# A change to a kernel

A Trainium2 kernel in Tile. Each change is traced through the code before it is run; then its result is given, and at the end why.

## The inputs

From the reference program:

~~~python
D_MODEL = 1024
BATCH = 1
SEQ = 512
DEPTH = 2
HEAD_DIM = 64
HG_HEADS = 4
HG_WIDTH = HG_HEADS * HEAD_DIM
HG_CHUNK = 64
ATT_HEADS = 8
ATT_KV_HEADS = 2
ATT_WIDTH = ATT_HEADS * HEAD_DIM
ATT_KV_WIDTH = ATT_KV_HEADS * HEAD_DIM
WINDOW = 128
ROPE_THETA = 10000.0
SG_GROUPS = 4
SG_WIDTH = SG_GROUPS * HEAD_DIM
SG_CHUNK = 128
MIX_WIDTH = HG_WIDTH + ATT_WIDTH + SG_WIDTH
IN_SPLITS = (HG_WIDTH, HG_WIDTH, HG_WIDTH, HG_WIDTH,
             ATT_WIDTH, ATT_KV_WIDTH, ATT_KV_WIDTH,
             SG_WIDTH, SG_WIDTH)
IN_WIDTH = sum(IN_SPLITS)
D_FF = 2816
PLE_DIM = 256
N_NORMS = 8
EPS = 1e-6
MASK_VALUE = -1e30
LB_FLOOR = 1e-30
kernel_name = "hybrid_hgrn2_swa_sink_sgu_macaron"
_drawn_inputs = setup_inputs
def setup_inputs(seed: int = 0) -> dict:
    key = jax.random.key(seed)
    ks = jax.random.split(key, 20)
    def nrm(k, shape, scale):
        return jax.random.normal(k, shape, jnp.float32) * scale
    x = nrm(ks[0], (BATCH, SEQ, D_MODEL), 1.0)
    p = nrm(ks[1], (DEPTH, BATCH, SEQ, PLE_DIM), 1.0)
    positions = (jnp.arange(SEQ, dtype=jnp.int32)[None, :]
                 + jax.random.randint(ks[2], (BATCH, 1), 0, 1024, dtype=jnp.int32))
    return {
        "x": x,
        "p": p,
        "positions": positions,
        "norm_gains": 1.0 + nrm(ks[3], (DEPTH, N_NORMS, D_MODEL), 0.05),
        "w_in": nrm(ks[4], (DEPTH, D_MODEL, IN_WIDTH), D_MODEL ** -0.5),
        "w_out": nrm(ks[5], (DEPTH, MIX_WIDTH, D_MODEL), MIX_WIDTH ** -0.5),
        "ffn1_gate_up": nrm(ks[6], (DEPTH, D_MODEL, 2 * D_FF), D_MODEL ** -0.5),
        "ffn1_down": nrm(ks[7], (DEPTH, D_FF, D_MODEL), D_FF ** -0.5),
        "ffn2_gate_up": nrm(ks[8], (DEPTH, D_MODEL, 2 * D_FF), D_MODEL ** -0.5),
        "ffn2_down": nrm(ks[9], (DEPTH, D_FF, D_MODEL), D_FF ** -0.5),
        "hgrn_lb_logits": nrm(ks[10], (DEPTH, HG_WIDTH), 0.5),
        "hgrn_norm_gain": 1.0 + nrm(ks[11], (DEPTH, HEAD_DIM), 0.05),
        "attn_sinks": nrm(ks[12], (DEPTH, ATT_HEADS), 0.5),
        "sg_ln_gain": 1.0 + nrm(ks[13], (DEPTH, SG_WIDTH), 0.05),
        "sg_spatial_w": nrm(ks[14], (DEPTH, SG_GROUPS, SG_CHUNK, SG_CHUNK), SG_CHUNK ** -0.5),
        "sg_spatial_b": 1.0 + nrm(ks[15], (DEPTH, SG_GROUPS, SG_CHUNK), 0.1),
        "ple_proj": nrm(ks[16], (DEPTH, PLE_DIM, D_MODEL), PLE_DIM ** -0.5),
        "ple_gate": nrm(ks[17], (DEPTH, D_MODEL, D_MODEL), D_MODEL ** -0.5),
    }
def setup_inputs(seed=0):
    import zlib
    import numpy as np
    out = dict(_drawn_inputs(seed))
    spreads = {}
    factors = {'attn_sinks': 7.766, 'sg_ln_gain': 3.297, 'hgrn_norm_gain': 3.585}
    for name, (base, spread) in spreads.items():
        noise = np.random.default_rng([zlib.crc32(name.encode()), seed]).standard_normal(out[name].shape)
        drawn = base * np.exp(spread * noise) if base else spread * noise
        out[name] = __import__('jax').numpy.asarray(drawn.astype(out[name].dtype))
    for name, factor in factors.items():
        out[name] = (out[name] * factor).astype(out[name].dtype)
    return out
~~~

## The kernel

This version passes the check below. Parts that the changes do not touch are left out, as marked.

~~~python
import math
from contextlib import ExitStack
import numpy as np
import concourse.bass as bass
import concourse.tile as tile
from concourse import mybir
from concourse._compat import with_exitstack
F32 = mybir.dt.float32
F32R = mybir.dt.float32r
I32 = mybir.dt.int32
U8 = mybir.dt.uint8
BF16 = mybir.dt.bfloat16
AF = mybir.ActivationFunctionType
ALU = mybir.AluOpType
AX = mybir.AxisListType
PSUM = bass.MemoryType.PSUM
P = 128
D = 1024
S = 512
NT = S // P
KD = D // P
DFF = 2816
KF = DFF // P
EPS = 1e-6
NLEV = 7
TINY = 1e-30
CUT = 2.0 ** -60
ALL = slice(None)
# ... lines 29 to 62 left out
def kernel_body(ctx: ExitStack, tc: tile.TileContext, a: dict, out: bass.AP, phases=None):
    nc = tc.nc
    seq = phases or [(l, f) for l in range(2) for f in ("ffn1", "mix", "ffn2", "ple")]
    const = ctx.enter_context(tc.tile_pool(name="const", bufs=1))
    dpool = ctx.enter_context(tc.tile_pool(name="dpool", bufs=1, space=bass.MemoryType.DRAM))
    hT_pool = ctx.enter_context(tc.tile_pool(name="hT", bufs=5))
    wpool = ctx.enter_context(tc.tile_pool(name="w", bufs=5))
    small = ctx.enter_context(tc.tile_pool(name="small", bufs=8))
    psum = ctx.enter_context(tc.tile_pool(name="psum", bufs=2, space=PSUM))
    bpool = ctx.enter_context(tc.tile_pool(name="boundary", bufs=1))
    upool = ctx.enter_context(tc.tile_pool(name="tiles", bufs=1))
    U_BUFS = {"l": 25, "t": 9, "r": 5, "h": 8}
    def ctile(name, shape, dt=F32, bufs=1):
        return const.tile(shape, dt, tag=name, name=name, bufs=bufs)
    PS_BUFS = {"pg": 2, "pm": 4, "pt": 2}
    def ps(name, tag):
        return psum.tile([P, 512], F32, tag=tag, name=name, bufs=PS_BUFS[tag])
    def ut(name, tag, dt=F32):
        return upool.tile([P, 512], dt, tag=tag, name=name, bufs=U_BUFS[tag])
    def bt(name):
        return ut(name, "r")
    def sm(name, w=1, tag="n"):
        return small.tile([P, 8], F32, tag="sm" + tag, name=name)[:, :w]
    def load_const(name, src, shape=None, dt=F32):
        t = ctile(name, shape or list(src.shape), dt)
        nc.sync.dma_start(t[:], src)
        return t
    HN = [slice(0, 512), slice(512, 1024)]
    def tsl(t):
        return slice(t * P, (t + 1) * P)
    ident = load_const("ident", a["c_ident"])
    h = [[ut("h", "h") for _ in range(2)] for _ in range(NT)]
    mhalf = ctile("mhalf", [P, 8])
    nc.vector.memset(mhalf[:], -0.5)
    WST = 2
    def split_lo(out_, in_, hi, eng=nc.vector):
        eng.tensor_tensor(out=out_, in0=in_, in1=hi.bitcast(F32), op=ALU.subtract)
    def load_w(view, k=None, utag=None, eng=nc.vector):
        st = wpool.tile([P, 1024], F32, tag="wst", name="wst", bufs=WST)
        nc.sync.dma_start(st[:].rearrange("p (a b) -> p a b", a=k) if k else st[:], view)
        if utag:
            his = [ut("uwh", utag, F32R) for _ in range(2)]
            los = [ut("uwl", utag, F32R) for _ in range(2)]
            for n in range(2):
                nc.scalar.copy(his[n][:], st[:, n * 512:(n + 1) * 512])
                split_lo(los[n][:], st[:, n * 512:(n + 1) * 512], his[n][:], eng)
            return lambda c, w=512: (his[c // 512][:, c % 512:c % 512 + w], los[c // 512][:, c % 512:c % 512 + w])
        hi = wpool.tile([P, 1024], F32R, tag="whi", name="whi")
        lo = wpool.tile([P, 1024], F32R, tag="wlo", name="wlo")
        nc.scalar.copy(hi[:], st[:])
        split_lo(lo[:], st[:], hi[:], eng)
        return lambda c, w=512: (hi[:, c:c + w], lo[:, c:c + w])
    def pow_mhalf(v, w=1, tag="n"):
        r = sm("r", w, tag)
        nc.gpsimd.tensor_tensor(out=r, in0=v, in1=mhalf[:, :w], op=ALU.pow)
        return r
    def load_gain(l, i):
        g = []
        for n in range(2):
            g.append(bpool.tile([P, 512], F32, tag="gain", name=f"gain{l}{i}{n}", bufs=4))
            nc.sync.dma_start(g[n][:], a["norm_gains"][l, i:i + 1, HN[n]].to_broadcast([P, 512]))
        return g
    def post_tile(t, parts, g, scale):
        sums = sm("ssq", 2)
        tmp = [bt("tmp") for _ in range(2)]
        v = sm("v")
        for n in range(2):
            nc.scalar.activation(tmp[n][:], parts[n], AF.Square, scale=1.0 / 32, accum_out=sums[:, n:n + 1])
            if n:
                nc.vector.tensor_scalar(out=v, in0=sums[:, 0:1], scalar1=sums[:, 1:2], scalar2=EPS, op0=ALU.add, op1=ALU.add)
            nc.vector.scalar_tensor_tensor(out=tmp[n][:], in0=parts[n], scalar=scale, in1=g[n][:],
                                           op0=ALU.mult, op1=ALU.mult)
        r = pow_mhalf(v)
        for n in range(2):
            nc.vector.scalar_tensor_tensor(out=h[t][n][:], in0=tmp[n][:], scalar=r, in1=h[t][n][:],
                                     op0=ALU.mult, op1=ALU.add)
    def big(name):
        return hT_pool.tile([P, 4, S], F32R, tag="hT", name=name)
    def new_hT(name, by_tile):
        return by_tile, [big(f"{name}{i}") for i in range(4)]
    def hT_cut(hT, q, t):
        by_tile, x = hT
        if by_tile:
            return x[t][:, q, :].rearrange("p (j s) -> p j s", j=4), x[t][:, 2 + q, :].rearrange("p (j s) -> p j s", j=4)
        return x[q][:, :, tsl(t)], x[2 + q][:, :, tsl(t)]
    def pre_tile(t, g, hT, tag="pt", later=False):
        ss = sm("ss", 2)
        hn = [bt("hn") for _ in range(2)]
        for n in range(2):
            nc.scalar.activation(hn[n][:], h[t][n][:], AF.Square, scale=1.0 / 32, accum_out=ss[:, n:n + 1])
        v = sm("v")
        nc.vector.tensor_scalar(out=v, in0=ss[:, 0:1], scalar1=ss[:, 1:2], scalar2=EPS, op0=ALU.add, op1=ALU.add)
        r = pow_mhalf(v)
        for n in range(2):
            nc.vector.scalar_tensor_tensor(out=hn[n][:], in0=h[t][n][:], scalar=r, in1=g[n][:], op0=ALU.mult, op1=ALU.mult)
        def turn(tag=tag, pin=lambda x: x):
            for q in range(2):
                pt = ps("ptr", tag)
                for j in range(4):
                    pin(nc.tensor.transpose(pt[:, j * P:(j + 1) * P], hn[q][:, j * P:(j + 1) * P], ident[:]))
                p3 = pt[:].rearrange("p (j s) -> p j s", j=4)
                hi, lo = hT_cut(hT, q, t)
                nc.scalar.copy(hi, p3)
                nc.vector.tensor_tensor(out=lo, in0=p3, in1=hi.bitcast(F32), op=ALU.subtract)
        if later:
            return turn
        turn()
    def split_ps(pt, name, tag):
        hi, lo = ut(name + "h", tag, F32R), ut(name + "l", tag, F32R)
        nc.scalar.copy(hi[:], pt)
        nc.vector.tensor_tensor(out=lo[:], in0=pt, in1=hi[:].bitcast(F32), op=ALU.subtract)
        return hi, lo
    def mm3(acc, lhs, rhs, first, last, pin=lambda x: x):
        (lh, ll), (rh, rl) = lhs, rhs
        pin(nc.tensor.matmul(acc, lh, rh, start=first, stop=False))
        pin(nc.tensor.matmul(acc, lh, rl, start=False, stop=False))
        pin(nc.tensor.matmul(acc, ll, rh, start=False, stop=last))
    def mm1(acc, lhs, rhs, x, first, last):
        nc.tensor.matmul(acc, lhs[x == 2], rhs[x == 1], start=first, stop=last)
    def cut(pair, sl):
        return pair[0][:, sl], pair[1][:, sl]
    def hT_k(hT, k, tok):
        by_tile, x = hT
        if by_tile:
            t, c = tok.start // P, slice(k % 4 * P, (k % 4 + 1) * P)
            return x[t][:, k // 4, c], x[t][:, 2 + k // 4, c]
        return x[k // 4][:, k % 4, tok], x[2 + k // 4][:, k % 4, tok]
    TAIL = 4
    chains, turns = [], {}
    def turn(t):
        if t in turns:
            turns.pop(t)()
    FT = [1, 3]
    HALVES = [slice(0, 256), slice(256, 512)]
    def ffn(l, w_gu, w_down, i, ends, hook):
        def load_gu(mp):
            w = {}
            eng = nc.gpsimd if mp == 0 and i == 0 else nc.vector
            for gu in range(2):
                for q in range(2):
                    c0 = gu * DFF + mp * 256
                    w[gu, q] = load_w(w_gu[q * 512:(q + 1) * 512, c0:c0 + 256].rearrange("(k p) c -> p k c", p=P), 4, eng=eng if gu == q == 0 else nc.vector,
                                       utag="l" if mp == 0 and gu == 0 else None)
            return w
        w = load_gu(0)
        yield
        hT = hTs[i]
        gT = [None] * KF
        turn(0)
        turn(1)
        for mp in range(KF // 2):
            parts = HALVES if mp == 0 else [slice(0, 512)]
            tags = [("pg", "pm"), ("pm", "pt")][mp % 2]
            acc = {(m, gu): ps(f"gu{m}{gu}", tags[m]) for m in range(2) for gu in range(2)}
            for tok in parts:
                for m in range(2):
                    for gu in range(2):
                        mms = [(k, x) for x in range(3) for k in range(KD)] if mp == 0 else [(k, x) for k in range(KD) for x in range(3)]
                        for k, x in mms:
                            mm1(acc[m, gu][:, tok], w[gu, k // 4]((k % 4) * 256 + m * P, P), hT_k(hT, k, tok), x,
                                (k, x) == mms[0], (k, x) == mms[-1])
                        if tok.stop == 256 and 2 * m + gu in FT:
                            turn(2 + FT.index(2 * m + gu))
                    if tok.stop == 512:
                        gT[mp * 2 + m] = ut("g", "l")
                        sg = ut("sg", "r")
                        nc.scalar.activation(sg[:], acc[m, 0][:], AF.Silu)
                        nc.vector.tensor_tensor(out=gT[mp * 2 + m][:], in0=acc[m, 1][:], in1=sg[:], op=ALU.mult)
            if mp + 1 < KF // 2:
                w = load_gu(mp + 1)
        gpost, npre = ends()
        ORD = {0: "pt", 1: "pg", 2: "pm", 3: "pm"}
        accs = {(t, n): ps(f"acc{t}{n}", ORD[t]) for t in range(NT) for n in range(2)}
        ws, gs = {}, {}
        for k in range(KF):
            if k == 4:
                hook()
            ws[k] = load_w(w_down[k * P:(k + 1) * P, :])
            gh, gl = ut("gh", "t", F32R), ut("gl", "t", F32R)
            nc.scalar.copy(gh[:], gT[k][:])
            nc.vector.tensor_tensor(out=gl[:], in0=gT[k][:], in1=gh[:].bitcast(F32), op=ALU.subtract)
            gs[k] = gh, gl
            if k < KF - TAIL:
                for t in range(NT):
                    for n in range(2):
                        mm3(accs[t, n][:], cut(gs[k], tsl(t)), ws[k](n * 512), k == 0, False)
        for t in range(NT):
            tail = [(n, k) for n in range(2) for k in range(KF - TAIL, KF)]
            for n, k in (sorted(tail, key=lambda x: x[1]) if t == NT - 1 else tail):
                mm3(accs[t, n][:], cut(gs[k], tsl(t)), ws[k](n * 512), False, k == KF - 1)
        for t in range(NT):
            chains.append((t, [accs[t, n][:] for n in range(2)], gpost, 0.5, npre))
    def ple(l, i, ends):
        wp = [load_w(a["ple_proj"][l, k * P:(k + 1) * P, :], utag="l") for k in range(2)]
        raw = [ut("praw", "r") for _ in range(2)]
        for j in range(2):
            nc.sync.dma_start(raw[j][:].rearrange("p (t c) -> p t c", t=2),
                              a["p"][l, 0, j * 256:(j + 1) * 256, :].rearrange("(t p) c -> p t c", p=P))
        pT = []
        for k in range(2):
            pt = ps("ppT", "pm")
            for t in range(NT):
                nc.tensor.transpose(pt[:, tsl(t)], raw[t // 2][:, (t % 2) * 256 + k * P:(t % 2) * 256 + (k + 1) * P], ident[:])
            pT.append(split_ps(pt[:], "pT", "t"))
        wg = [load_w(a["ple_gate"][l, k * P:(k + 1) * P, :], utag="l" if k < 3 else None) for k in range(KD)]
        yield
        hT = hTs[i]
        gpost, npre = ends()
        nturns = {}
        PT = [8, 3, 7, 11]
        for t in range(NT):
            pj = [ps("pj", "pm") for n in range(2)]
            gt = [ps("gate", "pg") for n in range(2)]
            for n in range(2):
                for k in range(2):
                    mm3(pj[n][:], cut(pT[k], tsl(t)), wp[k](n * 512), k == 0, k == 1)
            ks = list(range(KD)) if t < NT - 1 else [3, 4, 5, 6, 7, 0, 1, 2]
            steps = [(n, k) for n in range(2) for k in ks]
            if t == NT - 1:
                steps = [(n, k) for k in ks[:5] for n in range(2)] + [(n, k) for n in range(2) for k in ks[5:]]
            turn(t)
            for u, (n, k) in enumerate(steps):
                mm3(gt[n][:], hT_k(hT, k, tsl(t)), wg[k](n * 512), k == ks[0], k == ks[-1])
                if u == PT[0]:
                    turn(t + 1)
                if t == NT - 1 and u in PT[1:] and nturns[PT.index(u) - 1]:
                    nturns[PT.index(u) - 1]()
            ys = []
            for n in range(2):
                y = ut("y", "t")
                nc.scalar.activation(y[:], gt[n][:], AF.Sigmoid)
                nc.vector.tensor_tensor(out=y[:], in0=pj[n][:], in1=y[:], op=ALU.mult)
                ys.append(y[:])
            if t < NT - 1:
                post_tile(t, ys, gpost, 1.0)
                nturns[t] = npre(t, later=True)
        chains.append((NT - 1, ys, gpost, 1.0, npre))
    mixers = any(f == "mix" for _, f in seq)
    C = {}
    def mix_setup():
        for n in ("hm", "band", "inv"):
            C[n] = load_const(n, a["c_" + n])
        C["lmask"] = ctile("lmask", [P, NLEV * 64], U8)
        lm = ut("lmst", "r")
        nc.sync.dma_start(lm[:, :NLEV * 64], a["c_lmask"])
        nc.vector.tensor_copy(C["lmask"][:], lm[:, :NLEV * 64])
        C["spans"] = ctile("spans", [P, 8 * P], F32R)
# ... lines 310 to 354 left out
        MAGIC = 1.5 * 2 ** 23
        for nm, turn, off in (("sin", 0.0, 0.0), ("cos", 0.25, math.pi / 2)):
# ... lines 357 to 371 left out
        C["S"] = [[ctile(f"S{c}{i}", [P, P]) for i in range(2)] for c in range(2)]
# ... lines 373 to 375 left out
    def mix_params(l):
# ... lines 377 to 381 left out
        d["lng"] = ctile("lng", [P, 256])
# ... lines 383 to 385 left out
        raw = ut("sgw", "r")
# ... lines 387 to 389 left out
        pt = ps("wT", "pt")
# ... lines 391 to 395 left out
        return d
    def mix(l, i, ends, prms):
        yield from mix_body(l, i, ends, prms)
    def mix_body(l, i_, ends, prms):
        W = a["w_in"][l]
        tt, stt, ts_ = nc.vector.tensor_tensor, nc.vector.scalar_tensor_tensor, nc.vector.tensor_scalar
        act = nc.scalar.activation
        def rows_cols(c0, in_l=0):
            return [load_w(W[j * 256:(j + 1) * 256, c0:c0 + 512].rearrange("(k p) c -> p k c", p=P), 2,
                           "l" if j < in_l else None) for j in range(4)]
        def cols(c0):
            return [load_w(W[q * 512:(q + 1) * 512, c0:c0 + 256].rearrange("(k p) c -> p k c", p=P), 4) for q in range(2)]
        def tok_gemm(w, t, name):
            acc = ps(name, "pg")
            turn(t)
            for k in range(KD):
                if k == 3:
                    turn(t + 1)
                mm3(acc[:], hT_k(hT, k, tsl(t)), w[k // 2]((k % 2) * 512), k == 0, k == KD - 1)
            return acc
        def chan_gemm(w, m, name):
            acc = ps(name, "pg")
            for k in range(KD):
                mm3(acc[:], w[k // 4]((k % 4) * 256 + m * P, P), hT_k(hT, k, ALL), k == 0, k == KD - 1)
            return acc
        w = rows_cols(1792, 2)
        yield
        hT = hTs[i_]
        prm = prms[i_]
        ug = []
        for t in range(NT):
            acc = tok_gemm(w, t, "sg")
            u = ut("ug", "l")
            act(u[:], acc[:], AF.Gelu_apprx_tanh)
            st6, mv = sm("bn6", 6, "s"), sm("mv", 3, "s")
            nc.vector.bn_stats(st6, u[:, 256:])
# ... lines 432 to 435 left out
            nc.gpsimd.tensor_tensor(out=u[:, 256:], in0=u[:, 256:], in1=prm["lng"][:], op=ALU.mult)
            ug.append(u)
        pl = tc.keep_in_program_order(nc.scalar.preload_act_table_set("natural_log_exp_and_others"))
        def lact(*args, **kw):
            with tc.issue_after(pl.ins):
                act(*args, **kw)
        lbp = {k_: v_[:, 2 * l:2 * l + 2] for k_, v_ in C["lb"].items()}
        w = cols(256)
        kk, lfT = [], []
        for c in range(2):
# ... lines 446 to 458 left out
            lact(L[:], L[:], AF.Ln, bias=1.0)
            ts_(out=M[:], in0=ls[:], scalar1=sc["c"], scalar2=sc["A"], op0=ALU.add, op1=ALU.max)
            nc.vector.tensor_tensor(out=M[:], in0=M[:], in1=L[:], op=ALU.add)
            pt = ps("lfT", "pt")
            for n in range(NT):
                nc.tensor.transpose(pt[:, tsl(n)], M[:, tsl(n)], ident[:])
            lfT.append(split_ps(pt[:], "lfT", "l"))
        w = cols(0)
        qp = []
        dg, prods = [], []
        for c in range(2):
            z = chan_gemm(w, c, "zq")
            pads = [ut("qp", "l") for _ in range(2)]
            for i in range(2):
                for g in range(2):
                    act(pads[i][:, g * 256:(g + 1) * 256], z[:, i * 256:(i + 1) * 256], AF.Copy, scale=C["hm"][:, g:g + 1])
            qp.append(pads)
            prods.append(ut("qk", "t"))
            tt(out=prods[c][:], in0=z[:], in1=kk[c][:], op=ALU.mult)
        vt, gt = [ut("vt", "l") for _ in range(2)], [ut("gt", "l") for _ in range(2)]
        def gates(i):
            g, e = gt[i], ut("ge", "t")
            lact(e[:], g[:], AF.Abs)
            lact(e[:], e[:], AF.Exp, scale=-1.0)
            lact(e[:], e[:], AF.Ln, bias=1.0)
            stt(out=e[:], in0=g[:], scalar=0.0, in1=e[:], op0=ALU.min, op1=ALU.subtract)
            lact(e[:], e[:], AF.Exp)
            nc.gpsimd.tensor_tensor(out=g[:].rearrange("p (a d) -> p a d", d=64), in0=e[:].rearrange("p (a d) -> p a d", d=64),
                                    in1=prm["hgain"][:].unsqueeze(1).to_broadcast([P, 8, 64]), op=ALU.mult)
        def vtok(n):
            return vt[n // 2][:, (n % 2) * 256:(n % 2) * 256 + 256]
        oT = [dict() for _ in range(NT)]
        def sgu(n):
            pm = ps("sgm", "pt")
            for g in range(4):
                pin(nc.tensor.matmul(pm[:, g * 64:(g + 1) * 64], prm["wT"][:, tsl(g)], ug[n][:, 256 + g * 64:256 + (g + 1) * 64], start=True, stop=True))
            for g in range(4):
                gs = slice(g * 64, (g + 1) * 64)
                stt(out=ug[n][:, gs], in0=pm[:, gs], scalar=prm["sgb"][:, g:g + 1], in1=ug[n][:, gs], op0=ALU.add, op1=ALU.mult)
        def sg_out(i):
            pt = ps("sgT", "pt")
            for j in range(4):
                pin(nc.tensor.transpose(pt[:, tsl(j)], ug[2 * i + j // 2][:, tsl(j % 2)], ident[:]))
            o = split_ps(pt[:], "osg", "l")
            for j in range(4):
                oT[2 * i + j // 2][6 + j % 2] = cut(o, tsl(j))
        ogs = {}
        KENG = [nc.vector, nc.gpsimd]
        def hgrn(n, c, sh):
            TG = "th"
            E = []
# ... lines 510 to 528 left out
            K, Q = [], []
# ... lines 530 to 581 left out
                pin(nc.tensor.matmul(po[:, cs], qb, C["S"][c][n % 2][:], start=True, stop=False))
# ... lines 583 to 589 left out
        def hg_norm(i):
            og, sq = ogs[i], ut("sq", "t")
            o3, q3 = og[:].rearrange("p (a d) -> p a d", d=64), sq[:].rearrange("p (a d) -> p a d", d=64)
            act(sq[:], og[:], AF.Square)
            s8 = sm("s8", 8, "h")
            nc.vector.tensor_reduce(out=s8, in_=q3, axis=AX.X, op=ALU.add)
            ts_(out=s8, in0=s8, scalar1=1.0 / 64, scalar2=EPS, op0=ALU.mult, op1=ALU.add)
            r = pow_mhalf(s8, 8, "h")
            tt(out=og[:], in0=og[:], in1=gt[i][:], op=ALU.mult)
            tt(out=o3, in0=o3, in1=r.unsqueeze(2).to_broadcast([P, 8, 64]), op=ALU.mult)
        ohg = []
        def hg_out(i):
            pt = ps("hgT", "pt")
            for j in range(4):
                nc.tensor.transpose(pt[:, tsl(j)], ogs[i][:, tsl(j)], ident[:])
            if not i:
                ohg.append(big("ohg"))
            o = ohg[0][:, 2 * i, :], ohg[0][:, 2 * i + 1, :]
            nc.scalar.copy(o[0], pt[:])
            nc.vector.tensor_tensor(out=o[1], in0=pt[:], in1=o[0].bitcast(F32), op=ALU.subtract)
            for j in range(4):
                oT[2 * i + j // 2][j % 2] = cut(o, tsl(j))
        def sgu_pair(i):
            sgu(2 * i)
            sgu(2 * i + 1)
            sg_out(i)
        R0, R1 = slice(0, 64), slice(64, 128)
        kd, va, qr = [ut("kd", "l") for _ in range(2)], [], []
        def swap_halves(raw):
            sw = ut("sw", "r")
            for b in range(4):
                nc.sync.dma_start(sw[b * 32:b * 32 + 32, :], raw[(b ^ 1) * 32:(b ^ 1) * 32 + 32, :])
            return sw
        def rope(raw, sw, outs):
            t1 = ut("t1", "r")
            nc.gpsimd.tensor_tensor(out=t1[:], in0=raw[:], in1=C["cos"][:], op=ALU.mult)
            tt(out=raw[:], in0=sw[:], in1=C["sin"][:], op=ALU.mult)
            for rows, dst in outs:
                tt(out=dst[rows, :], in0=raw[rows, :], in1=t1[rows, :], op=ALU.add)
        def keys(raw, sw):
            rope(raw, sw, [(R0, kd[0]), (R1, kd[1])])
            nc.scalar.copy(kd[0][R1, :], kd[0][R0, :])
            nc.scalar.copy(kd[1][R0, :], kd[1][R1, :])
        def values_tok(raw, sw):
            pt = ps("avp", "pm")
            for n in range(NT):
                pin(nc.tensor.transpose(pt[:, tsl(n)], raw[:, tsl(n)], ident[:]))
            va.append(ut("va", "l"))
            nc.scalar.copy(va[0][:], pt[:])
        def query(raw, sw):
            q = ut("qr", "l")
            rope(raw, sw, [(ALL, q)])
            qr.append(q)
        fin = []
        LK = 7
        def products():
            w = rows_cols(512)
            for t in range(NT):
                acc = ps("ig", "pg" if t else "pm")
                for k in range(KD):
                    mm3(acc[:], hT_k(hT, k, tsl(t)), w[k // 2]((k % 2) * 512), k == 0, k == KD - 1, pin)
# ... lines 651 to 653 left out
                nc.scalar.copy(gt[t // 2][:, half], acc[:, 256:])
            def half_cols(c0):
                return [load_w(W[:, c0:c0 + P].rearrange("(k p) c -> p k c", p=P), KD)]
            late, w = None, half_cols(1536)
# ... lines 658 to 673 left out
            fin.append(late)
        def pin(ins):
            return tc.keep_in_program_order(ins)
        def attention(n):
# ... lines 678 to 707 left out
            PT = {}
            for g in range(2):
                for kb in range(nk):
                    pt = ps("pT", "pm")
# ... lines 712 to 730 left out
        X = [3, 3, 2, 8, 4, 2]
        def go(k):
            for _ in range(k):
                next(fill, None)
# ... lines 735 to 769 left out
        att = [attention(n) for n in range(NT)]
        next(att[0])
        for _ in fill:
            pass
        ks = [6, 7, 0, 1, 5, 2, 3, 4]
        wo = {k: load_w(a["w_out"][l, k * P:(k + 1) * P, :], utag="l" if k in ks[5:] else None) for k in ks}
        gpost, npre = ends()
        def out_gemm(t, keep):
            acc = [ps("wo", ("pg", "pt")[t % 2]) for n in range(2)]
            keep.append([x[:] for x in acc])
            first = 5 if t == NT - 1 else 4
            for n, k in [(n, k) for k in ks[:first] for n in range(2)] + [(n, k) for n in range(2) for k in ks[first:]]:
                mm3(acc[n][:], oT[t][k], wo[k](n * 512), k == ks[0], k == ks[-1], pin)
                yield
        def load_h(t):
            h[t] = [ut("h", "h") for _ in range(2)]
            for n in range(2):
                nc.sync.dma_start(h[t][n][:], aways[i_][t][n][:])
        for t in range(NT):
            load_h(t)
        U = [5, 1, 11, 13, 4, 2]
        nturns = {}
        for t in range(NT):
            keep = []
            for u, _ in enumerate(out_gemm(t, keep)):
# ... lines 795 to 805 left out
                if t < NT - 1 and u == U[3] + (2 if t == 0 else 0):
                    next(att[t + 1], None)
                if t and u == U[4] and nturns[t - 1]:
                    nturns[t - 1]("pm", pin)
            if t < NT - 1:
                post_tile(t, keep[0], gpost, 1.0)
                nturns[t] = npre(t, later=True)
        chains.append((NT - 1, keep[0], gpost, 1.0, npre))
    PRE = {"ffn1": 0, "mix": 2, "ffn2": 4, "ple": 6}
    hTs, aways = {}, {}
    def make_pre(i):
        if i >= len(seq):
            def fin(t, later=False):
                for n in range(2):
                    nc.sync.dma_start(out[0, tsl(t), HN[n]], h[t][n][:])
            return fin
        l, f = seq[i]
        g = load_gain(l, PRE[f])
        hTs[i] = new_hT(f"hT{i}", f == "ple")
        if f != "mix":
            return lambda t, tag="pt", later=False: pre_tile(t, g, hTs[i], tag, later)
        away = [[dpool.tile([P, 512], F32, tag=f"away{t}{n}", name=f"away{t}{n}") for n in range(2)] for t in range(NT)]
        aways[i] = away
        def pre(t, tag="pt", later=False):
            for n in range(2):
                nc.sync.dma_start(away[t][n][:], h[t][n][:])
            return pre_tile(t, g, hTs[i], tag, later)
        return pre
    def maker(i):
        def ends():
            l, f = seq[i]
            return load_gain(l, PRE[f] + 1), make_pre(i + 1)
        return ends
    prms = {}
    state = {"setup": not mixers}
    def hook_for(i):
        def hook():
            if i + 1 < len(seq) and seq[i + 1][1] == "mix":
                if not state["setup"]:
                    mix_setup()
                    state["setup"] = True
                prms[i + 1] = mix_params(seq[i + 1][0])
        return hook
    def phase(i):
        l, f = seq[i]
        if f == "mix":
            return mix(l, i, maker(i), prms)
        if f == "ple":
            return ple(l, i, maker(i))
        return ffn(l, a[f + "_gate_up"][l], a[f + "_down"][l], i, maker(i), hook_for(i))
    def drain(gen):
        for _ in gen:
            pass
    if seq[0][1] == "mix":
        hook_for(-1)()
    def load_x(t):
        for n in range(2):
            nc.sync.dma_start(h[t][n][:], a["x"][0, tsl(t), HN[n]])
    load_x(0)
    pre = make_pre(0)
    load_x(1)
    pre(0)
    pre(1, "pm")
    run = phase(0)
    next(run)
    load_x(2)
    load_x(3)
# ... lines 873 to 881 left out
        for t, parts, g, scale, npre in todo:
# ... lines 883 to 888 left out
_INS = ["x", "p", "positions", "norm_gains", "w_in", "w_out", "ffn1_gate_up", "ffn1_down", "ffn2_gate_up", "ffn2_down",
        "hgrn_lb_logits", "hgrn_norm_gain", "attn_sinks", "sg_ln_gain", "sg_spatial_w", "sg_spatial_b", "ple_proj", "ple_gate"]
def kernel(**inputs):
# ... lines 892 to 897 left out
    for name, arr in named.items():
        arrays[f"in_{name}_dram"] = arr
        aps[name] = nc.dram_tensor(f"in_{name}_dram", arr.shape, mybir.dt.from_np(arr.dtype), kind="ExternalInput").ap()
    o = nc.dram_tensor("out_0_dram", (1, S, D), F32, kind="ExternalOutput").ap()
# ... lines 902 to 906 left out
~~~

## The check

Each version is built for the chip and then run in the instruction-level simulator with its race detector on. The run must end, and the outputs must be finite and agree with the reference within bounds. A version can fail by a data race, a semaphore race, a deadlock, NaN or inf, wrong values, a read of memory that it has not written, or a refusal by the build. The simulator fills memory that was never written with NaN and refuses most reads of bytes that still belong to an earlier tile. Tile gives a tile its slot at its first write; tiles of one tag take their slots in the order in which the code first writes them, while other ready work may be reordered; a deadlock over slots is found when the kernel is built.

## Change 1, to the kernel above

~~~diff
--- before.py
+++ after.py
@@ -71,14 +71,25 @@
     psum = ctx.enter_context(tc.tile_pool(name="psum", bufs=2, space=PSUM))
     bpool = ctx.enter_context(tc.tile_pool(name="boundary", bufs=1))
     upool = ctx.enter_context(tc.tile_pool(name="tiles", bufs=1))
-    U_BUFS = {"l": 25, "t": 9, "r": 5, "h": 8}
+    U_BUFS = {"r": 5, "h": 8}
+    PHASE = {"ffn": {"u": (4, 1024), "s": (4, 1024), "x": (4, 1024), "z": (5, 1024)},
+             "mix": {"p": (8, 512), "e": (8, 512), "l": (9, 512), "t": (9, 512)},
+             "ple": {"a": (4, 1024), "b": (2, 1024), "q": (4, 512), "c": (4, 1024), "t": (10, 512)}}
+    cur = {}
+    def open_phase(kind):
+        cur.update(kind=kind, pool=tc.alloc_tile_pool(name=f"{kind}{len(cur)}", reuse_waits="tile"))
+    def close_phase():
+        cur["pool"].release()
     def ctile(name, shape, dt=F32, bufs=1):
         return const.tile(shape, dt, tag=name, name=name, bufs=bufs)
     PS_BUFS = {"pg": 2, "pm": 4, "pt": 2}
     def ps(name, tag):
         return psum.tile([P, 512], F32, tag=tag, name=name, bufs=PS_BUFS[tag])
     def ut(name, tag, dt=F32):
-        return upool.tile([P, 512], dt, tag=tag, name=name, bufs=U_BUFS[tag])
+        if tag in U_BUFS:
+            return upool.tile([P, 512], dt, tag=tag, name=name, bufs=U_BUFS[tag])
+        n, w = PHASE[cur["kind"]][tag]
+        return cur["pool"].tile([P, w], dt, tag=tag, name=name, bufs=n)
     def bt(name):
         return ut(name, "r")
     def sm(name, w=1, tag="n"):
@@ -97,18 +108,22 @@
     WST = 2
     def split_lo(out_, in_, hi, eng=nc.vector):
         eng.tensor_tensor(out=out_, in0=in_, in1=hi.bitcast(F32), op=ALU.subtract)
+    def w_pair():
+        return tuple(wpool.tile([P, 1024], F32R, tag=x, name=x) for x in ("whi", "wlo"))
     def load_w(view, k=None, utag=None, eng=nc.vector):
         st = wpool.tile([P, 1024], F32, tag="wst", name="wst", bufs=WST)
         nc.sync.dma_start(st[:].rearrange("p (a b) -> p a b", a=k) if k else st[:], view)
-        if utag:
+        if utag and PHASE[cur["kind"]][utag][1] == 1024:
+            hi, lo = ut("uwh", utag, F32R), ut("uwl", utag, F32R)
+        elif utag:
             his = [ut("uwh", utag, F32R) for _ in range(2)]
             los = [ut("uwl", utag, F32R) for _ in range(2)]
             for n in range(2):
                 nc.scalar.copy(his[n][:], st[:, n * 512:(n + 1) * 512])
                 split_lo(los[n][:], st[:, n * 512:(n + 1) * 512], his[n][:], eng)
             return lambda c, w=512: (his[c // 512][:, c % 512:c % 512 + w], los[c // 512][:, c % 512:c % 512 + w])
-        hi = wpool.tile([P, 1024], F32R, tag="whi", name="whi")
-        lo = wpool.tile([P, 1024], F32R, tag="wlo", name="wlo")
+        else:
+            hi, lo = w_pair()
         nc.scalar.copy(hi[:], st[:])
         split_lo(lo[:], st[:], hi[:], eng)
         return lambda c, w=512: (hi[:, c:c + w], lo[:, c:c + w])
@@ -145,7 +160,33 @@
         if by_tile:
             return x[t][:, q, :].rearrange("p (j s) -> p j s", j=4), x[t][:, 2 + q, :].rearrange("p (j s) -> p j s", j=4)
         return x[q][:, :, tsl(t)], x[2 + q][:, :, tsl(t)]
-    def pre_tile(t, g, hT, tag="pt", later=False):
+    combos, sums = {}, []
+    def token_sums(t, pts):
+        S, A = combos["S"], combos["A"]
+        if t < 2:
+            for q in range(2):
+                nc.scalar.copy(A[q][:].rearrange("p (j s) -> p j s", j=4)[:, :, tsl(t)], pts[q])
+            return
+        c = slice((t - 2) * P, (t - 1) * P)
+        a = [x[:].rearrange("p (j s) -> p j s", j=4)[:, :, c] for x in A]
+        st = wpool.tile([P, 1024], F32, tag="wst", name="ssum", bufs=WST)
+        s1, s3 = (st[:, n * 512:(n + 1) * 512].rearrange("p (j s) -> p j s", j=4) for n in range(2))
+        def halves(i, x):
+            hi, lo = (y[:].rearrange("p (j s) -> p j s", j=4)[:, :, c] for y in S[i])
+            nc.scalar.copy(hi, x)
+            split_lo(lo, x, hi)
+        nc.vector.tensor_tensor(out=s3, in0=a[0], in1=pts[0], op=ALU.subtract)
+        nc.scalar.copy(s1, pts[0])
+        nc.vector.tensor_tensor(out=s1, in0=pts[1], in1=s1, op=ALU.add)
+        def rest():
+            halves(1, s1)
+            nc.vector.tensor_tensor(out=a[0], in0=s1, in1=a[0], op=ALU.subtract)
+            halves(2, a[0])
+            nc.vector.tensor_tensor(out=a[1], in0=a[1], in1=a[0], op=ALU.subtract)
+            halves(3, s3)
+            halves(4, a[1])
+        sums.append(rest)
+    def pre_tile(t, g, hT, tag="pt", later=False, halved=False):
         ss = sm("ss", 2)
         hn = [bt("hn") for _ in range(2)]
         for n in range(2):
@@ -156,6 +197,7 @@
         for n in range(2):
             nc.vector.scalar_tensor_tensor(out=hn[n][:], in0=h[t][n][:], scalar=r, in1=g[n][:], op0=ALU.mult, op1=ALU.mult)
         def turn(tag=tag, pin=lambda x: x):
+            pts = []
             for q in range(2):
                 pt = ps("ptr", tag)
                 for j in range(4):
@@ -164,6 +206,9 @@
                 hi, lo = hT_cut(hT, q, t)
                 nc.scalar.copy(hi, p3)
                 nc.vector.tensor_tensor(out=lo, in0=p3, in1=hi.bitcast(F32), op=ALU.subtract)
+                pts.append(p3)
+            if halved:
+                token_sums(t, pts)
         if later:
             return turn
         turn()
@@ -194,42 +239,167 @@
             turns.pop(t)()
     FT = [1, 3]
     HALVES = [slice(0, 256), slice(256, 512)]
+    def open_ffn():
+        open_phase("ffn")
+        first = [[ut("uwh", "u", F32R), ut("uwl", "u", F32R)] for _ in range(2)]
+        combos["S"] = {i: [ut(f"S{i}{x}", "s" if i < 3 else "x", F32R) for x in "hl"] for i in (1, 2, 3, 4)}
+        combos["A"] = [ut("A32", "z") for _ in range(2)]
+        sums.clear()
+        combos["first"] = first
     def ffn(l, w_gu, w_down, i, ends, hook):
-        def load_gu(mp):
-            w = {}
-            eng = nc.gpsimd if mp == 0 and i == 0 else nc.vector
-            for gu in range(2):
-                for q in range(2):
-                    c0 = gu * DFF + mp * 256
-                    w[gu, q] = load_w(w_gu[q * 512:(q + 1) * 512, c0:c0 + 256].rearrange("(k p) c -> p k c", p=P), 4, eng=eng if gu == q == 0 else nc.vector,
-                                       utag="l" if mp == 0 and gu == 0 else None)
-            return w
-        w = load_gu(0)
+        def w_view(mp, gu, q):
+            c0 = gu * DFF + mp * 256
+            return w_gu[q * 512:(q + 1) * 512, c0:c0 + 256].rearrange("(k p) c -> p k c", p=P)
+        def four(x):
+            return x[:].rearrange("p (a b) -> p a b", a=4)
+        if "first" not in combos:
+            open_ffn()
+        first = combos.pop("first")
+        w = {}
+        for gu in range(2):
+            for q in range(2):
+                st = wpool.tile([P, 1024], F32, tag="wst", name="wst", bufs=WST)
+                nc.sync.dma_start(four(st), w_view(0, gu, q))
+                hi, lo = first[q] if gu == 0 else w_pair()
+                nc.scalar.copy(hi[:], st[:])
+                split_lo(lo[:], st[:], hi[:], nc.gpsimd if gu == q == 0 and i == 0 else nc.vector)
+                w[gu, q] = hi, lo
         yield
         hT = hTs[i]
-        gT = [None] * KF
+        S = combos["S"]
         turn(0)
         turn(1)
-        for mp in range(KF // 2):
-            parts = HALVES if mp == 0 else [slice(0, 512)]
-            tags = [("pg", "pm"), ("pm", "pt")][mp % 2]
-            acc = {(m, gu): ps(f"gu{m}{gu}", tags[m]) for m in range(2) for gu in range(2)}
-            for tok in parts:
-                for m in range(2):
-                    for gu in range(2):
-                        mms = [(k, x) for x in range(3) for k in range(KD)] if mp == 0 else [(k, x) for k in range(KD) for x in range(3)]
-                        for k, x in mms:
-                            mm1(acc[m, gu][:, tok], w[gu, k // 4]((k % 4) * 256 + m * P, P), hT_k(hT, k, tok), x,
-                                (k, x) == mms[0], (k, x) == mms[-1])
-                        if tok.stop == 256 and 2 * m + gu in FT:
-                            turn(2 + FT.index(2 * m + gu))
-                    if tok.stop == 512:
-                        gT[mp * 2 + m] = ut("g", "l")
-                        sg = ut("sg", "r")
-                        nc.scalar.activation(sg[:], acc[m, 0][:], AF.Silu)
-                        nc.vector.tensor_tensor(out=gT[mp * 2 + m][:], in0=acc[m, 1][:], in1=sg[:], op=ALU.mult)
-            if mp + 1 < KF // 2:
-                w = load_gu(mp + 1)
+        def operands(mp):
+            def raw(gu, q):
+                x = ut("wraw", "z" if mp % 2 else "u")
+                nc.sync.dma_start(four(x), w_view(mp, gu, q))
+                return x
+            def split(x):
+                hi, lo = w_pair()
+                nc.scalar.copy(hi[:], x[:])
+                split_lo(lo[:], x[:], hi[:])
+                return hi, lo
+            def sub(out, x, y):
+                nc.vector.tensor_tensor(out=out[:], in0=x[:], in1=y[:], op=ALU.subtract)
+            b11, b21 = raw(0, 0), raw(0, 1)
+            yield split(b11)
+            b12 = raw(1, 0)
+            yield split(b21)
+            b22 = raw(1, 1)
+            sub(b11, b12, b11)
+            yield split(b11)
+            sub(b11, b22, b11)
+            sub(b21, b21, b11)
+            yield split(b11)
+            sub(b12, b22, b12)
+            yield split(b22)
+            yield split(b12)
+            yield split(b21)
+        def moving(kind):
+            if kind in S:
+                hi, lo = S[kind]
+                return lambda k: (hi[:, k * 256:(k + 1) * 256], lo[:, k * 256:(k + 1) * 256])
+            half, q = kind
+            tok = HALVES[half]
+            return lambda k: (hT[1][q][:, k, tok], hT[1][2 + q][:, k, tok])
+        A11, A12, A22 = (0, 0), (0, 1), (1, 1)
+        MS = [("M1", A11), ("M2", A12), ("M5", 1), ("M6", 2), ("M3", 4), ("M7", 3), ("M4", A22)]
+        NMP = KF // 2
+        gd = [dpool.tile([P, 1024], F32, tag=f"gd{m}", name=f"gd{m}", bufs=2) for m in range(NMP)]
+        def pin(ins):
+            return tc.keep_in_program_order(ins)
+        def product(acc, w, kind, fresh):
+            mv = moving(kind)
+            for m in range(2):
+                for k in range(4):
+                    (wh, wl), (ah, al) = w, mv(k)
+                    c = slice(k * 256 + m * P, k * 256 + m * P + P)
+                    for n, (x, y) in enumerate([(wh, ah), (wh, al), (wl, ah)]):
+                        pin(nc.tensor.matmul(acc[:, m * 256:(m + 1) * 256], x[:, c], y, start=fresh and m == k == n == 0,
+                                             stop=m == 1 and k == 3 and n == 2, skip_group_check=True))
+        acc = {(m, gu): ps(f"gu{m}{gu}", ("pg", "pm")[m]) for m in range(2) for gu in range(2)}
+        def stream():
+            for mp in range(1, NMP):
+                for (name, kind), w in zip(MS, operands(mp)):
+                    yield mp, name, kind, w
+        ahead, queue = stream(), []
+        def prefetch(n=1):
+            for _ in range(n):
+                x = next(ahead, None)
+                if x:
+                    queue.append(x)
+        for tok in HALVES:
+            for m in range(2):
+                for gu in range(2):
+                    mms = [(k, x) for x in range(3) for k in range(KD)]
+                    for k, x in mms:
+                        hi, lo = w[gu, k // 4]
+                        c = slice((k % 4) * 256 + m * P, (k % 4) * 256 + m * P + P)
+                        mm1(acc[m, gu][:, tok], (hi[:, c], lo[:, c]), hT_k(hT, k, tok), x, (k, x) == mms[0], (k, x) == mms[-1])
+                    if tok.stop == 256 and 2 * m + gu in FT:
+                        turn(2 + FT.index(2 * m + gu))
+                if tok.stop == 512:
+                    sg = ut("sg", "r")
+                    nc.scalar.activation(sg[:], acc[m, 0][:], AF.Silu)
+                    nc.vector.tensor_tensor(out=G[:, m * 512:(m + 1) * 512], in0=acc[m, 1][:], in1=sg[:], op=ALU.mult)
+            if tok.stop == 256:
+                G = wpool.tile([P, 1024], F32, tag="wst", name="g", bufs=WST)
+                prefetch(1)
+                for f in sums:
+                    f()
+                sums.clear()
+                prefetch(2)
+        nc.sync.dma_start(gd[0][:], G[:])
+        LOOK = 4
+        st_ = {}
+        def m2(x):
+            return x[:].rearrange("p (m s) -> p m s", m=2)
+        def g_half(G, half):
+            return G[:].rearrange("p (m s) -> p m s", m=2)[:, :, HALVES[half]]
+        def step(mp, name, kind, w):
+            d = st_.setdefault(mp, {})
+            if name in ("M1", "M2", "M5"):
+                b = {"M1": "X", "M2": "Y", "M5": "Z"}[name]
+                d[b] = ps(b, ("pg", "pt")[mp % 2] if b == "X" else "pm")
+            bank = {"M2": "Y", "M5": "Z", "M3": "Z"}.get(name, "X")
+            product(d[bank][:], w, kind, name in ("M1", "M2", "M5"))
+            X, Y, Z = (d.get(x) for x in "XYZ")
+            add = nc.vector.tensor_tensor
+            if name == "M2":
+                d["c11"] = ut("c11", "r")
+                nc.scalar.copy(d["c11"][:], X[:])
+                add(out=d["c11"][:], in0=Y[:], in1=d["c11"][:], op=ALU.add)
+                nc.scalar.activation(d["c11"][:], d["c11"][:], AF.Silu)
+            if name == "M5":
+                d["c22"] = ut("c22", "r")
+                nc.scalar.copy(d["c22"][:], Z[:])
+            if name == "M6":
+                d["c12"] = ut("c12", "r")
+                nc.scalar.copy(d["c12"][:], X[:])
+            if name == "M3":
+                d["G"] = wpool.tile([P, 1024], F32, tag="wst", name="g", bufs=WST)
+                add(out=d["c12"][:], in0=Z[:], in1=d["c12"][:], op=ALU.add)
+                add(out=g_half(d["G"], 0), in0=m2(d["c12"]), in1=m2(d["c11"]), op=ALU.mult)
+            if name == "M7":
+                add(out=d["c22"][:], in0=X[:], in1=d["c22"][:], op=ALU.add)
+            if name == "M4":
+                sg = ut("sg", "r")
+                nc.scalar.activation(sg[:], X[:], AF.Silu)
+                add(out=g_half(d["G"], 1), in0=m2(sg), in1=m2(d["c22"]), op=ALU.mult)
+                nc.sync.dma_start(gd[mp][:], d["G"][:])
+        held = None
+        while True:
+            prefetch(LOOK - len(queue))
+            if not queue:
+                break
+            x = queue.pop(0)
+            if x[1] == "M4" and x[0] < NMP - 1:
+                held = x
+                continue
+            step(*x)
+            if x[1] == "M1" and held:
+                step(*held)
+                held = None
         gpost, npre = ends()
         ORD = {0: "pt", 1: "pg", 2: "pm", 3: "pm"}
         accs = {(t, n): ps(f"acc{t}{n}", ORD[t]) for t in range(NT) for n in range(2)}
@@ -238,10 +408,12 @@
             if k == 4:
                 hook()
             ws[k] = load_w(w_down[k * P:(k + 1) * P, :])
-            gh, gl = ut("gh", "t", F32R), ut("gl", "t", F32R)
-            nc.scalar.copy(gh[:], gT[k][:])
-            nc.vector.tensor_tensor(out=gl[:], in0=gT[k][:], in1=gh[:].bitcast(F32), op=ALU.subtract)
-            gs[k] = gh, gl
+            if k % 2 == 0:
+                gl, gh = ut("gl", "z", F32R), ut("gh", "z", F32R)
+                nc.sync.dma_start(gl[:].bitcast(F32), gd[k // 2][:])
+                nc.scalar.copy(gh[:], gl[:].bitcast(F32))
+                nc.vector.tensor_tensor(out=gl[:], in0=gl[:].bitcast(F32), in1=gh[:].bitcast(F32), op=ALU.subtract)
+            gs[k] = tuple(x[:, (k % 2) * 512:(k % 2 + 1) * 512] for x in (gh, gl))
             if k < KF - TAIL:
                 for t in range(NT):
                     for n in range(2):
@@ -252,8 +424,10 @@
                 mm3(accs[t, n][:], cut(gs[k], tsl(t)), ws[k](n * 512), False, k == KF - 1)
         for t in range(NT):
             chains.append((t, [accs[t, n][:] for n in range(2)], gpost, 0.5, npre))
+        close_phase()
     def ple(l, i, ends):
-        wp = [load_w(a["ple_proj"][l, k * P:(k + 1) * P, :], utag="l") for k in range(2)]
+        open_phase("ple")
+        wp = [load_w(a["ple_proj"][l, k * P:(k + 1) * P, :], utag="a") for k in range(2)]
         raw = [ut("praw", "r") for _ in range(2)]
         for j in range(2):
             nc.sync.dma_start(raw[j][:].rearrange("p (t c) -> p t c", t=2),
@@ -263,8 +437,8 @@
             pt = ps("ppT", "pm")
             for t in range(NT):
                 nc.tensor.transpose(pt[:, tsl(t)], raw[t // 2][:, (t % 2) * 256 + k * P:(t % 2) * 256 + (k + 1) * P], ident[:])
-            pT.append(split_ps(pt[:], "pT", "t"))
-        wg = [load_w(a["ple_gate"][l, k * P:(k + 1) * P, :], utag="l" if k < 3 else None) for k in range(KD)]
+            pT.append(split_ps(pt[:], "pT", "q"))
+        wg = [load_w(a["ple_gate"][l, k * P:(k + 1) * P, :], utag="bcc"[k] if k < 3 else None) for k in range(KD)]
         yield
         hT = hTs[i]
         gpost, npre = ends()
@@ -291,12 +465,14 @@
             for n in range(2):
                 y = ut("y", "t")
                 nc.scalar.activation(y[:], gt[n][:], AF.Sigmoid)
-                nc.vector.tensor_tensor(out=y[:], in0=pj[n][:], in1=y[:], op=ALU.mult)
-                ys.append(y[:])
+                out_ = y if t < NT - 1 else pj[n]
+                nc.vector.tensor_tensor(out=out_[:], in0=pj[n][:], in1=y[:], op=ALU.mult)
+                ys.append(out_[:])
             if t < NT - 1:
                 post_tile(t, ys, gpost, 1.0)
                 nturns[t] = npre(t, later=True)
         chains.append((NT - 1, ys, gpost, 1.0, npre))
+        close_phase()
     mixers = any(f == "mix" for _, f in seq)
     C = {}
     def mix_setup():
@@ -402,7 +578,7 @@
         act = nc.scalar.activation
         def rows_cols(c0, in_l=0):
             return [load_w(W[j * 256:(j + 1) * 256, c0:c0 + 512].rearrange("(k p) c -> p k c", p=P), 2,
-                           "l" if j < in_l else None) for j in range(4)]
+                           "e" if j < in_l else None) for j in range(4)]
         def cols(c0):
             return [load_w(W[q * 512:(q + 1) * 512, c0:c0 + 256].rearrange("(k p) c -> p k c", p=P), 4) for q in range(2)]
         def tok_gemm(w, t, name):
@@ -418,6 +594,7 @@
             for k in range(KD):
                 mm3(acc[:], w[k // 4]((k % 4) * 256 + m * P, P), hT_k(hT, k, ALL), k == 0, k == KD - 1)
             return acc
+        open_phase("mix")
         w = rows_cols(1792, 2)
         yield
         hT = hTs[i_]
@@ -462,20 +639,20 @@
             pt = ps("lfT", "pt")
             for n in range(NT):
                 nc.tensor.transpose(pt[:, tsl(n)], M[:, tsl(n)], ident[:])
-            lfT.append(split_ps(pt[:], "lfT", "l"))
+            lfT.append(split_ps(pt[:], "lfT", "e"))
         w = cols(0)
         qp = []
         dg, prods = [], []
         for c in range(2):
             z = chan_gemm(w, c, "zq")
-            pads = [ut("qp", "l") for _ in range(2)]
+            pads = [ut("qp", "e") for _ in range(2)]
             for i in range(2):
                 for g in range(2):
                     act(pads[i][:, g * 256:(g + 1) * 256], z[:, i * 256:(i + 1) * 256], AF.Copy, scale=C["hm"][:, g:g + 1])
             qp.append(pads)
             prods.append(ut("qk", "t"))
             tt(out=prods[c][:], in0=z[:], in1=kk[c][:], op=ALU.mult)
-        vt, gt = [ut("vt", "l") for _ in range(2)], [ut("gt", "l") for _ in range(2)]
+        vt, gt = [ut("vt", "l") for _ in range(2)], [ut("gt", "p") for _ in range(2)]
         def gates(i):
             g, e = gt[i], ut("ge", "t")
             lact(e[:], g[:], AF.Abs)
@@ -614,7 +791,7 @@
             sgu(2 * i + 1)
             sg_out(i)
         R0, R1 = slice(0, 64), slice(64, 128)
-        kd, va, qr = [ut("kd", "l") for _ in range(2)], [], []
+        kd, va, qr = [ut("kd", "p") for _ in range(2)], [], []
         def swap_halves(raw):
             sw = ut("sw", "r")
             for b in range(4):
@@ -637,7 +814,7 @@
             va.append(ut("va", "l"))
             nc.scalar.copy(va[0][:], pt[:])
         def query(raw, sw):
-            q = ut("qr", "l")
+            q = ut("qr", "p")
             rope(raw, sw, [(ALL, q)])
             qr.append(q)
         fin = []
@@ -772,7 +949,7 @@
         for _ in fill:
             pass
         ks = [6, 7, 0, 1, 5, 2, 3, 4]
-        wo = {k: load_w(a["w_out"][l, k * P:(k + 1) * P, :], utag="l" if k in ks[5:] else None) for k in ks}
+        wo = {k: load_w(a["w_out"][l, k * P:(k + 1) * P, :], utag=dict(zip(ks[5:], "eel")).get(k)) for k in ks}
         gpost, npre = ends()
         def out_gemm(t, keep):
             acc = [ps("wo", ("pg", "pt")[t % 2]) for n in range(2)]
@@ -811,6 +988,7 @@
                 post_tile(t, keep[0], gpost, 1.0)
                 nturns[t] = npre(t, later=True)
         chains.append((NT - 1, keep[0], gpost, 1.0, npre))
+        close_phase()
     PRE = {"ffn1": 0, "mix": 2, "ffn2": 4, "ple": 6}
     hTs, aways = {}, {}
     def make_pre(i):
@@ -823,7 +1001,7 @@
         g = load_gain(l, PRE[f])
         hTs[i] = new_hT(f"hT{i}", f == "ple")
         if f != "mix":
-            return lambda t, tag="pt", later=False: pre_tile(t, g, hTs[i], tag, later)
+            return lambda t, tag="pt", later=False: pre_tile(t, g, hTs[i], tag, later, f[:3] == "ffn")
         away = [[dpool.tile([P, 512], F32, tag=f"away{t}{n}", name=f"away{t}{n}") for n in range(2)] for t in range(NT)]
         aways[i] = away
         def pre(t, tag="pt", later=False):
@@ -862,6 +1040,7 @@
         for n in range(2):
             nc.sync.dma_start(h[t][n][:], a["x"][0, tsl(t), HN[n]])
     load_x(0)
+    open_ffn()
     pre = make_pre(0)
     load_x(1)
     pre(0)
~~~

### Trace

1. Hunks in order.
 - Pools: tags "l" and "t" leave `upool`. Per-phase pools ffn, mix and ple come from `open_phase`/`close_phase`.
 - `load_w`: a 1024-wide branch, and `w_pair` on "whi"/"wlo".
 - `token_sums`: writes `combos["A"]` (tag "z"), allocates "ssum" on "wst", writes `combos["S"]` (tags "s", "x") in a deferred `rest`.
 - `pre_tile`: new `halved` flag; its `turn` calls `token_sums`.
 - `open_ffn` and a new gate/up product with seven block products; X, Y, Z banks on "pg"/"pt"/"pm"; results go to DRAM `gd`.
 - Down projection reads `gd` into "z" tiles.
 - ple: tags a, b, c, q, t; the last token tile's `ys` stay in PSUM `pj`.
 - mix: tags e, p, l, t; open and close.
 - `make_pre` passes `f[:3] == "ffn"`; `open_ffn()` is called before `make_pre(0)`.

2. Space. Before: 25+9+5+8 = 47 tiles of 2 KiB = 94 KiB. After: "r" and "h" 26 KiB, plus ffn (4+4+4+5)×4 = 68 KiB, mix 34×2 = 68 KiB, or ple 16+8+8+16+20 = 68 KiB. If one phase pool is live at a time, the sum is again 94 KiB. No growth.

3. Block algebra. With A as token half × contraction half and B as contraction half × gate/up, `operands` makes b11 = B12−B11 (T1), then B22−T1 (T2), b21 = B21−T2 (that is −T4), b12 = B22−B12 (T3). Its yield order is B11, B21, T1, T2, B22, T3, −T4. `MS` pairs these with A11, A12, S1, S2, S4, S3, A22. In `token_sums`, s1 = A21+A22, a[0] becomes S1−A11, a[1] becomes A12−S2, s3 = A11−A21. X collects M1, +M6, +M7, −A22·T4; c11 = M1+M2; c12 = M1+M6+M5+M3; c22 = M5 + (M1+M6+M7). All four blocks are right.

4. PSUM bits. `start=fresh and m == k == n == 0` sets the clear only on the first matmul of a bank. The Trainium skill (PSUM) says that such a matmul clears the whole bank's bits over the quadrants written, and that a later matmul without it overwrites where the bit is clear. The m=1 columns 256–511 therefore start by overwriting. M6, M7 and M4 add where bits are set, and no other product uses X in between. VectorE reads: `add(out=..., in0=Y, in1=c11)` has one PSUM input, as does `pts[1] + s1`. Closed.

5. "whi" slots. At mp 0 the two gu=1 pairs are held and three are prefetched: 5 of 5. The sixth is written after mp 0's matmuls. Mid-loop: four queued plus one held M4 makes five, and M1's step comes before the next prefetch. Does order block? M1 of mp+1 is already split when it runs, then the held M4 runs. No cycle here. At the end M4 of mp 10 is not held (`x[0] < NMP - 1`).

6. "z" within a single ffn: 5 slots. `A32` takes two; mp 1 brings b11, b21, b12, b22. Three fit beside the A tiles, and the fourth needs a slot that an A tile or an earlier raw gives up. Afterwards mp 3, 5, 7, 9 bring four each, then gl/gh pairs. Within one ffn the A tiles end at `rest`, run in `for f in sums: f()` before `prefetch(2)`. For phase 0 alone that works: `open_ffn()` precedes `pre(0)` and `pre(1, "pm")`.

7. Who calls the halved turns for the second ffn? The sequence is ffn1, mix, ffn2, ple, twice. In mix, `gpost, npre = ends()` calls `make_pre(i + 1)` for ffn2, whose lambda passes `f[:3] == "ffn"` true. Then `nturns[t] = npre(t, later=True)` and, for t = 1, 2, 3 at `u == U[4]`, `nturns[t - 1]("pm", pin)`. So turns 0, 1 and 2 of ffn2 run inside mix, and each ends in `token_sums(t, pts)`.

8. Which tiles does `combos` name then? `open_ffn` is called in two places only: before `make_pre(0)`, and in `ffn` by `if "first" not in combos: open_ffn()`. The latter runs when ffn2's generator is first advanced. Could the left-out driver lines advance it before mix's body? They are unchanged; and if they did, `cur["kind"]` would be "ffn" while mix asks for tags such as "e", which `PHASE["ffn"]` lacks. So during mix `combos["A"]` still names ffn1's two A32 tiles, from a pool that `close_phase()` already released.

9. Follow ffn1's A tiles. mix's t = 0 turn emits `nc.scalar.copy(A[q]...[:, :, tsl(t)], pts[q])` into them, t = 1 likewise, and t = 2 reads the first of them and allocates "ssum". These are further accessors of the same tile objects. A tile's release depends on all its accessors, so the release of ffn1's A32 moves behind copies in mix. Those copies read `ptr`, which comes from `hn`, from `h` after mix's `post_tile`, hence from mix, which depends on ffn1's output.

10. Meanwhile ffn1 itself needs those slots. Tag "z" has 5: two are pinned by A32, leaving three. For mp 1, b11, b21 and b12 take the three. b22 is loaded at the third `prefetch` item (before M5's operand is yielded) and needs a fourth. b11 is released only after T1 and T2 are formed: `sub(b11, b22, b11)`, which reads b22. b21 is needed by `sub(b21, b21, b11)`, b12 by `sub(b12, b22, b12)`. None of the three can go before b22 is written. So b22 waits on an A32 release, which waits on mix, which waits on ffn1's mp 1. That is a slot cycle, on any schedule.

11. The same happens across pools: mix's pool reuses ffn's space with `reuse_waits="tile"`, so a mix tile placed on A32's bytes would wait for copies that mix itself produces late.

12. Other consequences behind it. `sums.clear()` in the second `open_ffn` throws away the `rest` appended at t = 2. The new A32 tiles get no copies for t = 0 and 1, yet turn(3) reads them in `tensor_tensor(out=s3, in0=a[0], ...)`, so unwritten memory is read. ple → ffn1 repeats this through `nturns[PT.index(u) - 1]()`. These would show only in a run.

13. Remaining places. ple's last `out_ = pj[n]` is an fp32 VectorE write to PSUM, legal, and it outlives `close_phase()` because it lies in `psum`. `gd` has DRAM write then read of the same tile, ordered by Tile. Tail "z": two gl/gh pairs held, four of five. Parts of mix are left out, so the full count of its tags cannot be formed.

14. Weighing. The stale `combos["A"]` use is certain in the full sequence. Its earliest effect is at the build: slot b22 of mp 1 in the first ffn waits on a tile whose last accessors lie in mix. If the cycle were somehow not formed, the unwritten A32 read of step 12 would follow; a refusal of access to a released pool is the other possibility. The forecast is a deadlock over slots, found when the kernel is built.

Verdict before the run: it deadlocks (chance of passing: 4 in 100).

### Result

The version deadlocked.

~~~text
DeadlockException: Deadlock detected!
Tile wraw_401 (needed by I-402, InstDMACopy from kernel.py::275) is waiting for a slot of tag 'z' of pool 'ffn0' (bufs=5); all of that tag's slots are held by A32_107, A32_108, wraw_367, wraw_369, wraw_395.
Tile gain030_5196 (needed by I-5197, InstDMACopy from kernel.py::138) is waiting for a slot of tag 'gain' of pool 'boundary' (bufs=4); all of that tag's slots are held by gain010_2760, gain011_2762, gain020_2764, gain021_2766.
Tile lng_12573 (needed by I-12574, InstDMACopy from kernel.py::559) is waiting for a slot of tag 'lng' (without tag= or offset=, a tile's tag is its name) of pool 'const' (bufs=1); all of that tag's slots are held by lng_3005.
Tile wraw_1091 (needed by I-1092, InstDMACopy from kernel.py::275) is waiting for a slot of tag 'u' of pool 'ffn0' (bufs=4); all of that tag's slots are held by wraw_637, wraw_639, wraw_672, wraw_703.
If the tiles on a line above must be live at the same time, raise bufs= for their tag or give some of them another tag.
  line 1081, in kernel: with tile.TileContext(nc) as tc:
~~~

## Trying a fix

Step 10 found this cycle, with steps 7 to 9 behind it: `wraw_401` is `b22` of the first gate/up block after mp 0, and the five "z" slots are held by `A32_107`, `A32_108` and the raws `wraw_367`, `wraw_369`, `wraw_395`. The sums must touch only the current ffn's tiles, after its turns.

~~~diff
--- before.py
+++ after.py
@@ -161,31 +161,30 @@
             return x[t][:, q, :].rearrange("p (j s) -> p j s", j=4), x[t][:, 2 + q, :].rearrange("p (j s) -> p j s", j=4)
         return x[q][:, :, tsl(t)], x[2 + q][:, :, tsl(t)]
-    combos, sums = {}, []
-    def token_sums(t, pts):
+    combos = {}
+    def token_sums(hT):
         S, A = combos["S"], combos["A"]
-        if t < 2:
-            for q in range(2):
-                nc.scalar.copy(A[q][:].rearrange("p (j s) -> p j s", j=4)[:, :, tsl(t)], pts[q])
-            return
-        c = slice((t - 2) * P, (t - 1) * P)
-        a = [x[:].rearrange("p (j s) -> p j s", j=4)[:, :, c] for x in A]
         st = wpool.tile([P, 1024], F32, tag="wst", name="ssum", bufs=WST)
-        s1, s3 = (st[:, n * 512:(n + 1) * 512].rearrange("p (j s) -> p j s", j=4) for n in range(2))
+        a0, a1, s = (x[:].rearrange("p (j s) -> p j s", j=4) for x in (A[0], A[1], st))
+        def block(half, q):
+            return [hT[1][x][:, :, HALVES[half]].bitcast(F32) for x in (q, 2 + q)]
+        def comb(out_, x, y, op):
+            nc.vector.tensor_tensor(out=out_, in0=x, in1=y, op=op)
         def halves(i, x):
-            hi, lo = (y[:].rearrange("p (j s) -> p j s", j=4)[:, :, c] for y in S[i])
+            hi, lo = (y[:].rearrange("p (j s) -> p j s", j=4) for y in S[i])
             nc.scalar.copy(hi, x)
             split_lo(lo, x, hi)
-        nc.vector.tensor_tensor(out=s3, in0=a[0], in1=pts[0], op=ALU.subtract)
-        nc.scalar.copy(s1, pts[0])
-        nc.vector.tensor_tensor(out=s1, in0=pts[1], in1=s1, op=ALU.add)
-        def rest():
-            halves(1, s1)
-            nc.vector.tensor_tensor(out=a[0], in0=s1, in1=a[0], op=ALU.subtract)
-            halves(2, a[0])
-            nc.vector.tensor_tensor(out=a[1], in0=a[1], in1=a[0], op=ALU.subtract)
-            halves(3, s3)
-            halves(4, a[1])
-        sums.append(rest)
-    def pre_tile(t, g, hT, tag="pt", later=False, halved=False):
+        comb(a0, *block(0, 0), ALU.add)
+        comb(s, *block(1, 0), ALU.add)
+        comb(a1, a0, s, ALU.subtract)
+        halves(3, a1)
+        for x in block(1, 1):
+            comb(s, s, x, ALU.add)
+        halves(1, s)
+        comb(a0, s, a0, ALU.subtract)
+        halves(2, a0)
+        comb(a1, *block(0, 1), ALU.add)
+        comb(a1, a1, a0, ALU.subtract)
+        halves(4, a1)
+    def pre_tile(t, g, hT, tag="pt", later=False):
         ss = sm("ss", 2)
         hn = [bt("hn") for _ in range(2)]
@@ -198,5 +197,4 @@
             nc.vector.scalar_tensor_tensor(out=hn[n][:], in0=h[t][n][:], scalar=r, in1=g[n][:], op0=ALU.mult, op1=ALU.mult)
         def turn(tag=tag, pin=lambda x: x):
-            pts = []
             for q in range(2):
                 pt = ps("ptr", tag)
@@ -207,7 +205,4 @@
                 nc.scalar.copy(hi, p3)
                 nc.vector.tensor_tensor(out=lo, in0=p3, in1=hi.bitcast(F32), op=ALU.subtract)
-                pts.append(p3)
-            if halved:
-                token_sums(t, pts)
         if later:
             return turn
@@ -245,5 +240,4 @@
         combos["S"] = {i: [ut(f"S{i}{x}", "s" if i < 3 else "x", F32R) for x in "hl"] for i in (1, 2, 3, 4)}
         combos["A"] = [ut("A32", "z") for _ in range(2)]
-        sums.clear()
         combos["first"] = first
     def ffn(l, w_gu, w_down, i, ends, hook):
@@ -346,7 +340,5 @@
                 G = wpool.tile([P, 1024], F32, tag="wst", name="g", bufs=WST)
                 prefetch(1)
-                for f in sums:
-                    f()
-                sums.clear()
+                token_sums(hT)
                 prefetch(2)
         nc.sync.dma_start(gd[0][:], G[:])
@@ -1002,5 +994,5 @@
         hTs[i] = new_hT(f"hT{i}", f == "ple")
         if f != "mix":
-            return lambda t, tag="pt", later=False: pre_tile(t, g, hTs[i], tag, later, f[:3] == "ffn")
+            return lambda t, tag="pt", later=False: pre_tile(t, g, hTs[i], tag, later)
         away = [[dpool.tile([P, 512], F32, tag=f"away{t}{n}", name=f"away{t}{n}") for n in range(2)] for t in range(NT)]
         aways[i] = away
~~~

The turns now write only `hT`, and `token_sums(hT)` runs once per ffn after all four, so both A32 tiles end before `b22` needs a "z" slot and mix and ple touch no ffn tile. The second ffn's unwritten reads vanish too. The sums use hi plus lo, which adds a small rounding. The temporary takes one of two "wst" slots before `G` is written. Left-out mix lines keep its tag counts open, so a hidden slot cycle remains the main risk. Chance of passing: 72 in 100.

The patched version passed the check.

The run confirms that the slot cycle is gone and, likewise, step 12's unwritten reads; the patched version was not run on a chip. It cures the fault: turns fill only `hT`, and each ffn sums its own blocks. It gives up making the sums turn by turn from the transposes in PSUM, and takes them from the rounded hi and lo halves. `combos` stays shared between phases, harmless while only ffn reads it.

## Why change 1 failed

The rule is Tile's: a tile's release depends on all its accessors, whichever phase issues them, and `close_phase()` does not end a tile's use by itself. Before the change a turn wrote only its own new `ptr` tiles and the `hT` tiles made for the phase it served, through `hTs[i]`, so a turn issued inside mix or ple could not prolong a tile that the earlier ffn needed back.

On a chip. The build stops while the instructions are being ordered, so no program exists and nothing reaches a chip.

The trace in hindsight. Steps 7 to 10 decide the case: step 8 found the stale `combos["A"]`, and the message prints the holders that step 10 had counted. Step 8 leaned on left-out driver lines, and the A32 tiles still held in the first phase's pool support it. Step 11's wait between pools is not named by the message. Step 14's other possibility, a refusal over a released pool, was not met. Step 12's second fault, unwritten A32 columns and a dropped `rest`, never came to a run; the patched version does not have it, since every ffn builds its sums from its own `hT`.

To carry over. When a helper called from several phases reaches tiles through a shared dictionary, check which phase's tiles it names at each call. One access from a later phase holds the slot until then, and closes a cycle if the earlier phase needs that slot to finish and the later access waits on what the earlier phase produces.
